# A change to a kernel

A Trainium2 kernel in raw Bass. Each change is traced through the code before it is run; then its result is given, and at the end why.

## The inputs

From the reference program:

~~~python
D_MODEL = 1024
BATCH = 1
SEQ = 512
DEPTH = 1
HEAD_DIM = 64
N_HEADS_A = 8
N_HEADS_B = 8
N_HEADS = N_HEADS_A + N_HEADS_B
D_A = N_HEADS_A * HEAD_DIM
D_B = N_HEADS_B * HEAD_DIM
D_MIX = D_A + D_B
N_IDX_HEADS = 4
IDX_DIM = 64
TOPK_MAX = 256
DIL_PATTERNS = ((128, 1), (512, 4), (2048, 16))
BLOCK = 128
N_BUCKETS = 32
MAX_DISTANCE = 128
EPS = 1e-6
SPLITS = (D_A, D_A, D_A, D_A, N_IDX_HEADS * IDX_DIM, IDX_DIM, N_IDX_HEADS, D_B, D_B, D_B, D_B)
D_IN = sum(SPLITS)
N_HEADS_2 = 8
N_KV = 2
GROUP = N_HEADS_2 // N_KV
ROT_DIM = HEAD_DIM // 4
ROPE_THETA = 500000.0
CMP_BLOCK = 32
CMP_STRIDE = 16
CMP_HIDDEN = 4 * HEAD_DIM
SEL_BLOCK = 64
SEL_TOPK = 16
WINDOW = 512
Q_BLOCK = 128
N_NSA_BRANCHES = 3
ATTN_WIDTH = N_HEADS_2 * HEAD_DIM
KV_WIDTH = N_KV * HEAD_DIM
POOL_WIDTH = 512
POOL_WINDOWS = (2, 4, 8, 16)
POOL_GROUP = POOL_WIDTH // len(POOL_WINDOWS)
D_FF = 4 * D_MODEL
IN_WIDTH = sum(IN_SIZES)
NEG_INF = -1e30
FORCE_SCORE = 1e4
_drawn_inputs = setup_inputs
def setup_inputs(seed=0):
    out = dict(first_inputs(seed))
    for name, value in second_inputs(seed + 1).items():
        if name != "x":
            out[name + "_2"] = value
    return out
def setup_inputs(seed=0):
    import zlib
    import numpy as np
    out = dict(_drawn_inputs(seed))
    spreads = {}
    factors = {'norm_gain': 5.57,
     'rel_bias': 6.114,
     'q_norm_a': 8.0,
     'k_norm_a': 8.0,
     'q_norm_b': 8.0,
     'k_norm_b': 8.0,
     'cmp_pe_k_2': 64.0,
     'cmp_pe_v_2': 64.0,
     'norm_mix_2': 8.0,
     'cmp_k_w1_2': 8.0,
     'cmp_k_w2_2': 8.0,
     'cmp_v_w1_2': 8.0,
     'cmp_v_w2_2': 8.0,
     'w_branch_attn_2': 8.0,
     'pool_scale_2': 25.301,
     'norm_mlp_2': 37.083}
    for name, (base, spread) in spreads.items():
        noise = np.random.default_rng([zlib.crc32(name.encode()), seed]).standard_normal(out[name].shape)
        drawn = base * np.exp(spread * noise) if base else spread * noise
        out[name] = __import__('jax').numpy.asarray(drawn.astype(out[name].dtype))
    for name, factor in factors.items():
        out[name] = (out[name] * factor).astype(out[name].dtype)
    return out
~~~

## The kernel

This version passes the check below. Parts that the changes do not touch are left out, as marked.

~~~python
from contextlib import ExitStack
import numpy as np
import concourse.bass as bass
from concourse import mybir
F32 = mybir.dt.float32
F32R = mybir.dt.float32r
ALU = mybir.AluOpType
ACT = mybir.ActivationFunctionType
AX = mybir.AxisListType
P = 128
S = 512
D = 1024
NT = S // P
KC = D // P
HD = 64
NH = 8
# ... lines 17 to 54 left out
def shape_constants():
# ... lines 56 to 74 left out
    for g, w in enumerate(POOL_WINDOWS):
# ... lines 76 to 78 left out
    half = N_BUCKETS // 2
# ... lines 80 to 88 left out
    def cols(a, c, n, at=0, width=512):
# ... lines 90 to 95 left out
NATS = HEADED + ("kv2", "kwvg", "q2")
def weight_units(w):
    w1, w2 = w["w_in"], w["w_in_2"]
    def rows(a, c, n, u):
        return (n, [(0, n, a[2 * u * P:2 * (u + 1) * P, c:c + n].rearrange("(k p) n -> p k n", p=P))])
    def cols(a, c, n=P, at=0):
        return (at, n, a[:, c:c + n].rearrange("(k p) n -> p k n", p=P))
    def many(a, name, c, count=4):
        return [(name, e, P, [cols(a, c + P * e)]) for e in range(count)]
    def nats(a, name, c, n=512):
        return [(name, u, *rows(a, c, n, u)) for u in range(4)]
    units = []
    for name, c in zip(HEADED, (KB, QB, VB, KA, QA, VA)):
        units += nats(w1, name, c)
    kwvg = [("kwvg", u, 280, [(0, 280, w["w_kwvg"][:, 560 * u:560 * (u + 1)].rearrange("p (k n) -> p k n", n=280))]) for u in range(4)]
    units += many(w1, "zb", ZB) + many(w1, "za", ZA)
    units += nats(w2, "kv2", KV2) + kwvg + nats(w2, "q2", Q2)
    units += many(w2, "pool", POOL) + many(w2, "ga", MERGE, KC) + many(w2, "gb", MERGE + D, KC)
    branch = [[(4 * P * n, 4 * P, P, w[a][:, P * e:P * (e + 1)].rearrange("(k p) n -> p k n", p=P))
               for n, a in enumerate(("w_branch_attn_2", "w_branch_pool_2"))] for e in range(KC)]
    return units, branch
def build(nc, w, out):
    groups = weight_groups(w)
    number = {name: n for n, (name, _) in enumerate(groups)}
    units, branch = weight_units(w)
    unit_of = {(name, k): u for u, (name, k, _, _) in enumerate(units)}
    U2 = unit_of[("kv2", 0)]
    sums_kept = nc.dram_tensor("sums_kept", (NP, P, PAIR), F32).ap()
    x_kept = nc.dram_tensor("x_kept", (NT, P, D), F32).ap()
    copies = nc.dram_tensor("bias_copies", (COPIES, 2 * NH, VEC), F32).ap()
    steps1 = [(i, br, 2 * c + r) for br in ("b", "a") for c in range(4) for i in range(NT) for r in range(2)]
    steps2 = [(i, br, 2 * m + r) for i in range(NT) for m in range(NH // 2) for br in ("s", "w") for r in range(2)]
    combos = [t for t, (i, br, h) in enumerate(steps1) if br == "a" and i > 0]
    NS = len(steps1)
    HALF = NS // 2
    FILL1 = [(g, c) for g in ("zb", "za") for c in range(4)]
    FILL2 = [("gb", e) for e in range(2, 8)]
    fill1 = [(m * 7 // 8, FILL1[m // KC], m % KC) for m in range(KC * len(FILL1))]
    GB2_FRONT = 3
    fill2 = [(m - GB2_FRONT if m < 32 else 32 + (m - 32) * 4 // 3 if m < 44 else 2 * m - 40, FILL2[m // KC], m % KC)
             for m in range(GB2_FRONT, KC * len(FILL2))]
    filled = {tile: t for t, tile, k in fill1 if k == KC - 1}
    LOW1 = {1: unit_of[("zb", 3)], **{filled[tile] + 2: unit_of[tile] + HI_UNITS for tile in FILL1 if unit_of[tile] + HI_UNITS < U2}}
    SILU_STEP = [filled[FILL1[2 * n + 1]] for n in range(4)]
# ... lines 140 to 145 stand in the diff
    A1 = [("qi", 0), ("qi", 1), ("ki", 0)]
    LAST_ORDER = {g: (2, 3, 1, 0) if g == "va" else range(NT) for g in HEADED}
    A1 += [(g, i) for g in HEADED for i in LAST_ORDER[g]]
    A1_DENSE = len(A1)
    A1 += FILL1
    A2 = [(g, i) for g in ("kv2", "kwvg", "q2") for i in range(NT)]
    A2 += [("pool", g) for g in range(4)]
    A2 += [("hidk", 0), ("hidv", 0)]
    A2 += [("ga", e) for e in range(4)]
    A2 += [("kcmp", 0), ("vcmp", 0)]
    A2 += [tile for g in range(4) for tile in (("ga", 4 + g), ("pm", g))]
    A2 += [("gb", e) for e in range(2)]
    A2_DENSE = len(A2)
    A2 += FILL2
    A3 = [("ff", c) for c in range(DFF // P)]
    AT = {tile: n for n, tile in enumerate(A1 + A2 + A3)}
    BRANCH = [(0, 1), (1, 1), (0, 0), (1, 0)] + [(e, n) for e in range(2, KC) for n in (1, 0)]
    branch_last = {e: max(BRANCH.index((e, 0)), BRANCH.index((e, 1))) for e in range(KC)}
    A1_END, A2_END = len(A1), len(A1) + len(A2)
    T1 = [("rsb", 0), ("wi", 0)] + [("qk", g, i) for g in ("kb", "qb", "ka", "qa") for i in range(NT)]
    for t in range(0, NS + 4, 2):
        if t % NH == 2 and t >= 18:
            T1 += [("mx", (t - 18) // NH)]
        T1 += [("pt", t - 2 + n) for n in range(2) if 2 <= t < NS + 2]
    T1 += [("mx", NS // NH - 1)]
    T2 = [("h2", i, c) for i in range(NT) for c in range(2)]
    T2 += [("kv", n, g) for n in range(3) for g in range(G2)]
    T2 += [("q2", c) for c in range(2)]
    T2 += [("kcT", 0)] + [("ec", n) for n in range(2)]
    T3 = [("pt", NS + u) for u in range(NS)]
    T3 += [("h3", i, c) for i in range(NT) for c in range(2)]
    TT = {tile: n for n, tile in enumerate(T1 + T2 + T3)}
    with ExitStack() as ctx:
        def sb(name, shape):
            return ctx.enter_context(nc.sbuf_tensor(name, shape, F32))
        def sem(name):
            return ctx.enter_context(nc.semaphore(name))
        bank = [ctx.enter_context(nc.psum_tensor(f"bank{b}", [P, 512], F32)) for b in range(8)]
        x = sb("x", [P, NT, D])
        x_at = nc.sbuf_base - 4 * NT * D
        hT_at = nc.sbuf_base
        hT = sb("hT", [P, KC * 512])
        wring_at = nc.sbuf_base
        wring = sb("wring", [P, (RAW_UNITS + HI_UNITS) * UNIT + KC * S])
# ... lines 190 to 198 left out
        def region(n, at=None):
            if at is not None:
# ... lines 201 to 211 left out
        spans = {1: slice(0, 256), 2: slice(256, 640), 3: slice(640, 1152)}
# ... lines 213 to 278 left out
        h_tmp = {"h2": [qk1[:, 1, 3, m, :] for m in (0, 3)], "h3": ptmp}
# ... lines 280 to 314 left out
        qk1_half = half("qk1_half", 2 * 4 * 4 * S, ("arena", 0))[:, :].rearrange("p (b c m s) -> p b c m s", b=2, c=4, m=4)
# ... lines 316 to 320 left out
        Q_HI, Q_LO, K_HI, K_LO = range(4)
        OUTS, MIX_HI, MIX_LO = Q_HI, Q_LO, K_HI
        mix_place = lambda k: (0, k - 4) if k >= 4 else (1, k)
        def wo_raw(n, k, count=1):
            if n == 0:
                return v1["vb"][:, k:k + count, :] if k < 4 else qk1[:, 0, k - 4:k - 4 + count, K_LO, :]
            return strips[:, k:k + count, :] if k < 4 else qk1[:, 0, k - 4:k - 4 + count, OUTS, :]
        def wo_low_of(n, k, count=1):
            if n == 0:
                return vb_half[:, k:k + count, :] if k < 4 else qk1_half[:, 0, k - 4:k - 4 + count, K_LO, :]
            return st_half[:, k:k + count, :] if k < 4 else qk1_half[:, 0, k - 4:k - 4 + count, OUTS, :]
        def wo_high_of(n, k, count=1):
            if n == 1 and k < 4:
                return sp_half[:, k:k + count, :]
            if n == 1:
                return za_half[:, k - 4:k - 3, :] if k < 6 else qk1_half[:, 1, 2:3, (K_LO, OUTS)[k % 2], :]
            return zb_half[:, k:k + count, :] if k < 4 else qk1_half[:, 1, (k - 4) // 2:(k - 4) // 2 + 1, (K_LO, OUTS)[k % 2], :]
# ... lines 338 to 343 left out
        w_hi = [half(f"w_hi{n}", D, ("arena", at)) for n, at in enumerate(unit_at)]
        w_lo = [half(f"w_lo{n}", D, ("arena", at + D)) for n, at in enumerate(unit_at)]
        ring3 = lambda m: m % 3 if m else 3
        s_hi = [half(f"s_hi{n}", PAIR, ("arena", at)) for n, at in enumerate((20576, 16384, 18528, 22624))]
# ... lines 348 to 350 left out
        f_hi = [half(f"f_hi{n}", D, at) for n, at in enumerate(f_at)]
        f_lo = [half(f"f_lo{n}", D, at) for n, at in enumerate(f_low_at)]
# ... lines 353 to 421 left out
        a_free = sem("a_free")
        t_full = sem("t_full")
        t_free = sem("t_free")
        r_full = sem("r_full")
# ... lines 426 to 435 left out
        mixed_lo_done = sem("mixed_lo_done")
# ... lines 437 to 442 left out
        o_free = sem("o_free")
# ... lines 444 to 468 left out
        wo_lo_done = sem("wo_lo_done")
# ... lines 470 to 519 left out
        def last_use(name):
            if name == "block2":
                return r_full, R_OUT2
            if name[:2] == "wo" or name[:3] == "w2o":
                return r_full, (R_BRANCH if name[:2] == "wo" else R_FF) - (1 if name[-1] == "0" else 0)
        def halves(name, i, c):
            return KC + 2 * NT * ("h2", "h3").index(name) + 2 * i + c
# ... lines 527 to 538 left out
        def _(sp):
# ... lines 540 to 546 left out
            def load_branch(e):
                sp.wait_ge(a_full, A2_END)
                if e >= 3:
                    sp.wait_ge(r_full, R_BRANCH + branch_last[e - 3] + 1)
# ... lines 551 to 587 left out
            for n, (name, parts) in enumerate(groups):
# ... lines 589 to 602 left out
                if name == "block2":
                    for u in range(U2 + RAW_UNITS, len(units)):
# ... lines 605 to 609 left out
                        if u == U2 + 5:
                            sp.wait_ge(zeroed, 1)
                            for m, a in enumerate(("cmp_k_w2_2", "cmp_v_w2_2")):
# ... lines 613 to 672 left out
            for order, i in enumerate((2, 3, 0, 1)):
                for n in range(2):
                    if (i, n) == (1, 1):
                        continue
# ... lines 677 to 688 left out
        def _(pe):
            mm = nc.tensor.matmul
            def a_bank(tile):
                n = AT[tile]
                if n >= 2:
                    pe.wait_ge(a_free, n - 1)
# ... lines 695 to 700 left out
            def three(b, weights, cols, act, rows, weights_first, start, stop):
                (w_high, w_low), (a_high, a_low) = weights, act
                for n, (wt, a) in enumerate(((w_high, a_high), (w_high, a_low), (w_low, a_high))):
                    lhs, rhs = wt[:, cols], a[:, rows]
                    if not weights_first:
                        lhs, rhs = rhs, lhs
                    last = mm(b, lhs, rhs, start=(start and n == 0), stop=(stop and n == 2))
                return last
            def unit(u):
                return u_hi[u % HI_UNITS], u_lo[u % RAW_UNITS]
            def nat_unit(name, k, width=512, tiles=range(NT), behind=None):
                u = unit_of[(name, k)]
                pe.wait_ge(u_lo_done, u + 1)
                for i in tiles:
                    if k == 0:
                        if name == "kb":
                            pe.wait_ge(a_free, min(i, 2) + 1)
                        elif name == "kv2":
                            pe.wait_ge(h_lo_done, halves("h2", i, 1) + 1)
                            pe.wait_ge(r_free, R_BRANCH - NT + i + 1)
                        else:
                            pe.wait_ge(a_free, AT[(NATS[NATS.index(name) - 1], i)] + 1)
                    for c in range(2):
                        last = three(bank[i][:, 0:width], unit(u), slice(c * width, (c + 1) * width), (h_hi, h_lo),
                                     slice((2 * k + c) * S + i * P, (2 * k + c) * S + (i + 1) * P), False,
# ... lines 726 to 730 left out
                    if behind is not None:
                        behind(k, i)
            def t_unit(name, e, chunks=range(KC), width=P):
# ... lines 734 to 737 left out
                for k in chunks:
                    last = three(bank[AT[(name, e)] % 2][0:width, :], unit(u), slice(k * width, (k + 1) * width), (h_hi, h_lo),
                                 slice(k * S, (k + 1) * S), True, k == 0, k == KC - 1)
# ... lines 741 to 763 left out
            for k in range(KC):
                pe.wait_ge(first_lo_done, k + 1)
                pe.wait_ge(h_lo_done, k + 1)
                for m, width in enumerate((P, P, HD + IDX_HEADS)):
                    cols = slice(m * P, m * P + width)
                    last = three(bank[m][0:width, :], (first_hi[:, k, :], first_lo[:, k, :]), cols, (h_hi, h_lo),
                                 slice(k * S, (k + 1) * S), True, k == 0, k == KC - 1)
# ... lines 771 to 781 left out
            rows = lambda h: slice((h % 2) * HD, (h % 2) * HD + HD)
            def index_products(i, c):
# ... lines 784 to 790 left out
                for n, (q, k) in enumerate(((qi_hi, ki_hi), (qi_hi, ki_lo), (qi_lo, ki_hi))):
# ... lines 792 to 796 left out
            def index_weights():
                pe.wait_ge(a_free, AT[("ki", 0)] + 1)
# ... lines 799 to 803 left out
            INDEX_AT = {1: (0, 2), 2: (0, 2), 3: (0, 1)}
            def behind_kb(k, i):
                if (k, i) == (0, 2):
                    index_weights()
                if k > 0 and i in INDEX_AT[k]:
                    index_products(k, INDEX_AT[k].index(i))
            for k in range(4):
                nat_unit("kb", k, tiles=(3, 0, 1, 2) if k == 0 else range(NT), behind=behind_kb)
            for g, done in zip(HEADED[1:], ("kb", "qb", None, "ka", "qa")):
                for k in range(4):
                    nat_unit(g, k, tiles=LAST_ORDER[g] if k == 3 else range(NT))
                    if done is not None and k in (1, 2):
                        turn_heads(done, 2 * k - 2)
                        turn_heads(done, 2 * k - 1)
            pe.wait_ge(a_free, AT[("va", 3)] + 1)
            def pair1(t):
                for n, (q, k) in enumerate(((Q_HI, K_HI), (Q_HI, K_LO), (Q_LO, K_HI))):
                    for u in (t, t + 1):
                        i, br, h = steps1[u]
                        m = "ba".index(br)
                        last = mm(bank[2 + u % 2][:, 0:(i + 1) * P], qk1_half[rows(h), m, h // 2, q, i * P:(i + 1) * P],
                                  qk1_half[rows(h), m, h // 2, k, 0:(i + 1) * P], start=(n == 0), stop=(n == 2))
                        if n == 2:
                            last.then_inc(s_full, 1)
            def turn1(u):
                pe.wait_ge(e_done, u + 1)
                b = t_bank(("pt", u))
                for j in range(steps1[u][0] + 1):
                    last = nc.tensor.transpose(b[:, j * P:(j + 1) * P], logits1[u % 4][:, j * P:(j + 1) * P], ident)
                last.then_inc(t_full, 1)
            def value1(u):
                i, br, h = steps1[u]
                o, at = u // NH, u % NH * HD
                pe.wait_ge(t_free, TT[("pt", u)] + 1)
                if u % NH == 0 and o >= 2:
                    pe.wait_ge(o_free, o - 1)
                for j in range(i + 1):
                    last = mm(bank[6 + o % 2][:, at:at + HD], probsT1[u % 2][:, j * P:(j + 1) * P],
                              v1["v" + br][:, j, h * HD:(h + 1) * HD], start=(j == 0), stop=(j == i))
                last.then_inc(pv_done, 1)
            def mixed_transposes(o):
                pe.wait_ge(o_free, o + 1)
                b = t_bank(("mx", o))
# ... lines 847 to 852 stand in the diff
                if t == HALF:
                    pe.wait_ge(t_free, TT[("qk", "qa", 3)] + 1)
                if t < NS:
                    if t >= 2:
                        pe.wait_ge(l_done, t)
# ... lines 858 to 863 stand in the diff
                    if 2 <= t < NS + 2:
# ... lines 865 to 875 stand in the diff
                        ready(i, n)
                        r = r0 + 2 * i + n
                        if r >= 4:
                            pe.wait_ge(r_free, r - 3)
                        for k in range(KC):
# ... lines 881 to 900 stand in the diff
            for k in range(2):
                nat_unit("kv2", k, tiles=[NT - 1])
            for k in range(2, 4):
                nat_unit("kv2", k)
            for k in range(4):
                nat_unit("kwvg", k, 280)
            for k in range(4):
                nat_unit("q2", k)
            pe.wait_ge(a_free, AT[("kwvg", NT - 1)] + 1)
            for n in range(4):
                if n == 2:
                    pe.wait_ge(rope_done, 1)
                for g in range(G2):
                    b = t_bank(("kv", n, g)) if n < 3 else bank[6 + g]
                    for i in range(NT):
                        last = nc.tensor.transpose(b[:, i * P:(i + 1) * P],
                                                   dup[:, n, i, g, :, :].rearrange("p r d -> p (r d)"), ident)
                    last.then_inc(t_full if n < 3 else side_full, 1)
                t_unit("pool", n)
            pe.wait_ge(t_free, TT[("kv", 1, G2 - 1)] + 1)
            for m, name in enumerate(("ck", "cv")):
                pe.wait_ge(ckv_in[m], 16 * 8)
                b = a_bank((("hidk", "hidv")[m], 0))
                for c in range(2):
                    for j in range(16):
                        last = mm(b[:, 64 * c:64 * c + G2 * NC], ckv[name][:, j, c * P:(c + 1) * P],
                                  blk[m][:, :, :, j].rearrange("p g c -> p (g c)"), start=(j == 0), stop=(j == 15))
                last.then_inc(a_full, 1)
            pe.wait_ge(rope_done, 2)
            for c in range(4):
                if c >= 2:
                    pe.wait_ge(side_free, c - 1)
                b = t_bank(("q2", c)) if c < 2 else bank[4 + c]
                for i in range(NT):
                    last = nc.tensor.transpose(b[:, i * P:(i + 1) * P], q2[:, i * 512 + c * P:i * 512 + (c + 1) * P], ident)
                last.then_inc(t_full if c < 2 else side_full, 1)
            for e in range(4):
                t_unit("ga", e)
            pe.wait_ge(small2_in, 48)
            pe.wait_ge(a_free, AT[("hidv", 0)] + 1)
            b = a_bank(("kcmp", 0))
            for g in range(G2):
                for m in range(2):
                    last = mm(b[0:NC, g * HD:(g + 1) * HD], hidk[:, m, g, 0:NC], ccw[:, 0, m, :], start=(m == 0), stop=(m == 1))
# ... lines 945 to 951 left out
            for e in range(4, 8):
# ... lines 953 to 961 left out
                three(a_bank(("pm", e - 4))[:, :], (poolw_hi, poolw_lo), slice((e - 4) * P, (e - 3) * P), (uT_hi, uT_lo),
                      slice((e - 4) * S, (e - 3) * S), True, True, True).then_inc(a_full, 1)
# ... lines 964 to 966 left out
            for i in range(NT):
                for m in range(NH // 2):
                    at = (i % 2 * NH + 2 * m) * NCP
                    k = slice(m // 2 * 2 * NCP, (m // 2 + 1) * 2 * NCP)
                    for s, (q, kc) in enumerate(((q2T_hi, kcT_hi), (q2T_hi, kcT_lo), (q2T_lo, kcT_hi))):
# ... lines 972 to 984 left out
            pe.wait_ge(a_free, AT[("vcmp", 0)] + 1)
# ... lines 986 to 992 left out
            def pair2(t):
                for n, (q, k) in enumerate(((q2T_hi, kT2_hi), (q2T_hi, kT2_lo), (q2T_lo, kT2_hi))):
# ... lines 995 to 1007 left out
            def value2(t):
# ... lines 1009 to 1014 left out
                if t % NH == 0:
                    pe.wait_ge(o_free, NS // NH + o - 1)
                for j in range(i + 1):
                    for part in (pt_hi, pt_lo):
                        last = mm(bank[6 + o % 2][:, at:at + 256], v2_both[:, "sw".index(br), j, h // GROUP, :, :].rearrange("p m d -> p (m d)"),
                                  part[n][:, 256 * j:256 * (j + 1)], start=(br == "s" and j == 0 and part is pt_hi),
                                  stop=(br == "w" and j == i and part is pt_lo))
                last.then_inc(pv_done, 2)
            R = 2 * NT
            def branch_product(at, chunks=range(4)):
# ... lines 1025 to 1029 left out
                for k in chunks:
                    last = three(bank[(2 * NT + at) % 4][:, :], (br_hi[e % 3], br_lo[e % 3]), slice((4 * n + k) * P, (4 * n + k + 1) * P),
                                 act, slice(k * S, (k + 1) * S), True, k == 0, k == 3)
                if chunks[-1] == 3:
                    last.then_inc(r_full, 1)
            for t in range(0, NS + 6, 2):
# ... lines 1036 to 1045 left out
                if t == NS:
                    pe.wait_ge(a_free, A2_END)
# ... lines 1048 to 1061 left out
            def product2(b, i, n, k):
                if i == 0 and n == 0:
                    pe.wait_ge(m_lo_done, k + 1)
                return three(b, (w2o_hi[n], w2o_lo[n]), slice(k * 512, (k + 1) * 512), (m_hi[k], m_lo[k]),
                             slice(i * P, (i + 1) * P), False, k == 0, k == KC - 1)
            h3 = lambda i: h_transposes("h3", xn3, 2 * NT, [i])
            residual(R, ready2, product2, h3)
            R += 2 * NT
            def ff_tile(c, first, end):
                for k in range(KC):
                    last = three(bank[AT[("ff", c)] % 2][:, first:end], (w_hi[ring3(c)], w_lo[ring3(c)]), slice(k * P, (k + 1) * P),
                                 (h_hi, h3_lo), slice(k * S + first, k * S + end), True, k == 0, k == KC - 1)
# ... lines 1074 to 1090 left out
            pe.wait_ge(a_free, A2_END + NF - 2)
            def product(m, t, b, tokens, cols, start, stop, low=0):
                w = (s_hi[m % 4], s_lo[pair_place(m)])
                f = (f_hi[f_place(m)], f_lo[f_place(m)])
                token = slice(tokens + t * P, tokens + (t + 1) * P)
                high, lows = slice(cols, cols + S), slice(low + cols, low + cols + S)
# ... lines 1097 to 1099 left out
            def first_of(m, q, t):
                b = bank[(2 * q + 2 + t) % 8][:, :]
                return product(m, t, b, D // 4 * (2, 0, 1, 3)[q], S * (3, 0, 1, 2)[q], m == 0, m == NP - 1)
            def second_of(m, q, t):
                b = bank[2 * q + 2 + t][:, :]
                return product(m, t, b, D // 4 * q, S * (1, 2, 0)[q], m == NP, m == 2 * NP - 1, S)
            for m in range(NP - 2):
                pe.wait_ge(f_lo_done, m + 1)
                for q in range(4):
                    if m == 0 and q == 3:
                        pe.wait_ge(a_free, A2_END + NF)
# ... lines 1111 to 1145 left out
        def _(act):
# ... lines 1147 to 1151 left out
            def take(tile):
# ... lines 1153 to 1197 left out
                elif kind == "vcmp":
                    for r in range(4):
                        rows = slice(NCP * r, NCP * r + NCP)
# ... lines 1201 to 1213 left out
                last.then_inc(a_free, 1)
# ... lines 1215 to 1228 left out
            def head_high(g, i):
# ... lines 1230 to 1235 left out
                run(qk1_half[:, "ba".index(g[1]), :, Q_HI if g[0] == "q" else K_HI, i * P:(i + 1) * P],
# ... lines 1237 to 1246 left out
            def branch_high(e):
# ... lines 1248 to 1250 left out
                if e >= 3:
                    act.wait_ge(r_full, R_BRANCH + branch_last[e - 3] + 1)
# ... lines 1253 to 1258 left out
            def squares(base, r0, i):
                act.wait_ge(ss_done, base + i)
                act.wait_ge(r_free, r0 + 2 * (i + 1))
# ... lines 1262 to 1304 left out
            for g, done in zip(HEADED, (None, "kb", "qb", None, "ka", "qa")):
                for k in range(3):
                    high(unit_of[(g, k)] + HI_UNITS)
                    if g == "kb":
                        for h in range(IDX_HEADS):
                            index_relu(k + 1, h)
                    if done is not None and k > 0:
                        head_high(done, 2 * k - 2)
                        head_high(done, 2 * k - 1)
                for i in LAST_ORDER[g]:
                    take((g, i))
                high(unit_of[(g, 3)] + HI_UNITS)
                if g[0] != "v":
                    head_root(g)
            def mixed_high(o):
                act.wait_ge(t_free, TT[("mx", o)] + 1)
                at, c = mix_place(MIXED[o])
                run(qk1_half[:, at, c, MIX_HI, :], zT[:, MIXED[o], :], ACT.Copy).then_inc(mixed_hi_done, 1)
            def wo_high(m):
                n, k, count = WO[m]
                act.wait_ge(wo_in[2 * n + k // 4], 16)
                if m == 0:
                    act.wait_ge(mixed_lo_done, 4)
                if (n, k) == (0, 5):
                    act.wait_ge(t_full, TT[("mx", 4)] + 1)
                if (n, k) == (0, 7):
                    act.wait_ge(t_full, TT[("mx", 5)] + 1)
                if n == 1 and k in (4, 5):
                    act.wait_ge(mixed_lo_done, k + 1)
                if (n, k) == (1, 7):
                    act.wait_ge(t_full, TT[("mx", 6)] + 1)
                if n == 1 and k < 4:
                    act.wait_ge(l_done, HALF + NH * (3 if k < 2 else 4))
                run(wo_high_of(n, k, count), wo_raw(n, k, count), ACT.Copy).then_inc(wo_hi_done, 1)
            def silu(tile):
                act.wait_ge(a_free, AT[tile] + 1)
                z = zT[:, (0 if tile[0] == "za" else 4) + tile[1], :]
                run(z, z, ACT.Silu).then_inc(z_done, 1)
            for t in range(NS):
                exps(t, steps1, 0, den, logits1)
                if t - 2 in SILU_STEP:
                    for n in range(2):
                        silu(FILL1[2 * SILU_STEP.index(t - 2) + n])
                if t + 2 in LOW1:
                    high(LOW1[t + 2])
                if t % NH == 3 and t >= 19:
                    mixed_high((t - 19) // NH)
# ... lines 1352 to 1360 stand in the diff
            for i in range(NT):
                if i >= 1:
                    input_high("h2", i - 1)
                squares(NT, 0, i)
            input_high("h2", NT - 1)
            nc.scalar.preload_act_table(ACT.Sigmoid)
            def split_high(m):
                if m < 4:
                    n = TT[("kv", 2, m)] if m < 2 else 0
                    act.wait_ge(*((t_full, n + 1) if m < 2 else (side_full, m - 1)))
                    run(kT2_hi[:, m, :], bank[4 + n % 2 if m < 2 else 4 + m][:, :], ACT.Copy).then_inc(qk2_hi_done, 1)
                else:
                    c = m - 4
                    n = TT[("q2", c)] if c < 2 else 0
                    act.wait_ge(*((t_full, n + 1) if c < 2 else (side_full, c + 1)))
                    run(q2T_hi[:, c, :], bank[4 + n % 2 if c < 2 else 4 + c][:, :], ACT.Copy, scale=SCALE).then_inc(qk2_hi_done, 1)
            for tile in A2[:A2_DENSE]:
                kind, i = tile
                if tile in (("pool", 2), ("pool", 3)):
                    for m in range(2):
                        split_high(2 * (i - 2) + m)
                if tile == ("ga", 0):
                    for m in range(4, 8):
                        split_high(m)
                    act.wait_ge(x_out, 16 * NT)
                    for n, br in enumerate("sw"):
                        act.wait_ge(a_free, AT[("kv2" if br == "s" else "kwvg", NT - 1)] + 1)
                        run(v2_both[:, n, :, :, 0, :], v2[br].rearrange("p i (g d) -> p i g d", g=G2), ACT.Copy).then_inc(v2_hi_done, 1)
                if kind == "hidk":
                    act.wait_ge(zeroed, 1)
                if tile == ("ga", 7):
                    act.wait_ge(t_free, TT[("kcT", 0)] + 1)
                    run(kcT_hi[:, :], kcT.rearrange("p g r c -> p (g r c)"), ACT.Copy).then_inc(kc_hi_done, 1)
                if tile == ("ga", 4):
                    act.wait_ge(small2_in, 48)
                    run(poolw_hi[:, :], poolw.rearrange("p g d -> p (g d)"), ACT.Copy).then_inc(pool_hi_done, 1)
                    for g in range(4):
                        act.wait_ge(pooled, g + 1)
                        run(uT_hi[:, g * S:(g + 1) * S], uT[:, g, :], ACT.Copy).then_inc(pool_hi_done, 1)
                if tile == ("gb", 0):
                    for n in range(2):
                        act.wait_ge(cl_done, n + 1)
                        run(ec_of[n], ec_of[n], ACT.Exp).then_inc(ce_done, 1)
# ... lines 1404 to 1426 left out
            def low_rows(o):
                act.wait_ge(pv_done, NS + NH * (o + 1))
                if o >= 1:
                    act.wait_ge(o_free, NS // NH + o)
# ... lines 1431 to 1461 left out
            for e in range(KC):
                if e + 3 < KC:
                    branch_high(e + 3)
                n, c = e // 4, slice(UNIT * (e % 4), UNIT * (e % 4 + 1))
# ... lines 1466 to 1568 left out
        def _(dve):
            v = nc.vector
            count = [0]
            def step(ins):
                count[0] += 1
                ins.then_inc(dve_step, 1)
                dve.wait_ge(dve_step, count[0])
            def norm(base, i, xn):
                dve.wait_ge(sq_done, base + i + 1)
                step(v.reciprocal(rs[:, base + i:base + i + 1], rs[:, base + i:base + i + 1]))
                if i >= 2:
                    dve.wait_ge(t_full, TT[("h2" if base == NT else "h3", i - 2, 1)] + 1)
                v.tensor_scalar(xn[:, i % 2, :], x[:, i, :], rs[:, base + i:base + i + 1], None, ALU.mult).then_inc(xn_done, 1)
            def head_sum(g, i):
                m = NT * ("kb", "qb", "ka", "qa").index(g) + i
                dve.wait_ge(a_free, AT[(g, i)] + 1)
# ... lines 1585 to 1592 left out
            def head_low(g, i):
# ... lines 1594 to 1596 left out
                place = qk1_half[:, "ba".index(g[1]), :, :, i * P:(i + 1) * P]
# ... lines 1598 to 1609 left out
            def take_halves(name, i, factor, lo):
                tmps = [h_tmp[name][c].rearrange("p (k s) -> p k s", k=4) for c in range(2)]
                for c in range(2):
# ... lines 1613 to 1616 left out
                    by = zT[:, 4 * c:4 * c + 4, i * P:(i + 1) * P] if factor is None else \
# ... lines 1618 to 1624 left out
            def add_x(r0, i, halves_of=range(2)):
                for n in halves_of:
                    r = r0 + 2 * i + n
                    dve.wait_ge(r_full, r + 1)
                    xs = x[:, i, n * 512:(n + 1) * 512]
                    v.tensor_tensor(xs, xs, bank[r % 4][:, :], ALU.add).then_inc(r_free, 1)
            def qi_low(c):
                dve.wait_ge(qi_hi_done, c + 1)
                dve.wait_ge(a_free, AT[("qi", c)] + 1)
# ... lines 1634 to 1656 left out
            dve.wait_ge(a_free, AT[("ki", 0)] + 1)
# ... lines 1658 to 1686 left out
            def search(count):
                for _ in range(count):
# ... lines 1689 to 1693 left out
            for g, done in zip(HEADED[1:], ("kb", "qb", None, "ka", "qa")):
                counts = per_slot[g]
                if done is not None:
# ... lines 1697 to 1699 left out
                if done is not None:
                    head_invert(done)
                search(counts[0])
                for k in range(3):
                    low(unit_of[(g, k)] + HI_UNITS)
                    if done is not None and k > 0:
# ... lines 1706 to 1718 left out
            def finish1(o):
# ... lines 1720 to 1723 left out
                v.tensor_tensor(by_head(qk1[:, o // 4, o % 4, OUTS, :]), by_head(bank[6 + o % 2][:, :]),
                                gr.unsqueeze(2).to_broadcast([P, NH, HD]), ALU.mult).then_inc(o_free, 1)
            def mix(o):
                n = TT[("mx", o)]
                k = MIXED[o]
# ... lines 1729 to 1731 left out
            def gate_rows(tile):
# ... lines 1733 to 1736 left out
                v.tensor_tensor(z[:, 3 * P:S], bank[n % 2][:, 3 * P:S], rs_row[1], ALU.mult).then_inc(a_free, 1)
            def mixed_low(o):
                k = MIXED[o]
                at, c = mix_place(k)
                dve.wait_ge(mixed_hi_done, o + 1)
                v.tensor_tensor(qk1_half[:, at, c, MIX_LO, :], zT[:, k, :], qk1_half[:, at, c, MIX_HI, :].bitcast(F32), ALU.subtract)\
                    .then_inc(mixed_lo_done, 1)
            def wo_low(m):
                n, k, count = WO[m]
                dve.wait_ge(wo_hi_done, m + 1)
                v.tensor_tensor(wo_low_of(n, k, count), wo_raw(n, k, count), wo_high_of(n, k, count).bitcast(F32), ALU.subtract)\
                    .then_inc(wo_lo_done, 1)
            dve.wait_ge(strips_b_in, 16 * P // COPIES)
            for t in range(0, NS + 4, 2):
                for u in (t, t + 1):
                    if u < NS:
                        n = (steps1[u][0] + 1) * P
                        b = bias1(u)
                        dve.wait_ge(s_full, u + 1)
                        if u >= 4:
                            dve.wait_ge(t_full, TT[("pt", u - 4)] + 1)
                        v.tensor_tensor_reduce(logits1[u % 4][:, 0:n], bank[2 + u % 2][:, 0:n], b, -1.0, BIG, ALU.add, ALU.min,
                                               negm[:, u:u + 1]).then_inc(l_done, 1)
                if t >= 18 and t % NH == 2:
                    mix((t - 18) // NH)
                for u in (t - 2, t - 1):
                    if 0 <= u < NS:
                        k = TT[("pt", u)]
                        n = (steps1[u][0] + 1) * P
                        dve.wait_ge(t_full, k + 1)
                        if u >= 2:
                            dve.wait_ge(pv_done, u - 1)
                        v.tensor_copy(probsT1[u % 2][:, 0:n], bank[4 + k % 2][:, 0:n]).then_inc(t_free, 1)
                for f, tile, k in fill1:
                    if f in (t, t + 1) and k == KC - 1:
                        gate_rows(tile)
                if t == 0:
                    for i in range(1, NT):
                        v.tensor_scalar(mask_of[i], score_of[i], TAKEN, NEG, ALU.not_equal, ALU.mult).then_inc(masks_done, 1)
                if t >= 10 and t % NH == 2:
                    finish1((t - 10) // NH)
                if t >= 20 and t % NH == 4:
                    mixed_low((t - 20) // NH)
                for u in (t, t + 1):
                    if u in LOW1:
                        low(LOW1[u])
                    if u - 2 in WO_HIGH:
                        wo_low(WO_HIGH[u - 2])
# ... lines 1785 to 1792 stand in the diff
            dve.wait_ge(x_in, 16 * NT)
            for i in range(NT):
                add_x(0, i, [0])
                if i >= 1:
                    take_halves("h2", i - 1, V_G2, h_lo)
                add_x(0, i, [1])
                norm(NT, i, xn2)
                if i < 2:
                    low(U2 + 2 + i)
            take_halves("h2", NT - 1, V_G2, h_lo)
            for u in range(4, 11):
                low(U2 + u)
            def rope(view, heads, cos, sin, n=P, tiles=NT):
                x1, x2 = view[:, :, :, 0:ROT], view[:, :, :, ROT:2 * ROT]
                size = tiles * heads * ROT
                tmp = [r[0:n, 0:size].rearrange("p (i h d) -> p i h d", i=tiles, h=heads) for r in rope_tmp]
                v.tensor_tensor(tmp[0], x1, cos, ALU.mult)
                v.tensor_tensor(tmp[1], x2, sin, ALU.mult)
                v.tensor_tensor(tmp[2], x2, cos, ALU.mult)
                step(v.tensor_tensor(tmp[3], x1, sin, ALU.mult))
                v.tensor_tensor(x1, tmp[0], tmp[1], ALU.subtract)
                return v.tensor_tensor(x2, tmp[2], tmp[3], ALU.add)
            def angles(at, heads):
                return consts[:, at:at + NT * ROT].rearrange("p (i d) -> p i d", i=NT).unsqueeze(2).to_broadcast([P, NT, heads, ROT])
            dve.wait_ge(a_free, AT[("kwvg", NT - 1)] + 1)
            dve.wait_ge(consts_in, 32)
            for m in (2, 3):
                last = rope(dup[:, m, :, :, :, :].rearrange("p i g r d -> p i (g r) d"), 4, angles(C_COS, 4), angles(C_SIN, 4))
                if m == 2:
                    step(last)
            last.then_inc(rope_done, 1)
            dve.wait_ge(rope_done, 1)
            for u in range(11, 13):
                low(U2 + u)
            for m in range(2):
                pe_at = (V_PEK, V_PEV)[m]
                for g in range(G2):
                    n = TT[("kv", m, g)]
                    dve.wait_ge(t_full, n + 1)
                    for half in range(2):
                        rows = slice(half * HD, (half + 1) * HD)
                        src = bank[4 + n % 2][rows, 16 * half:16 * half + NC * 16].rearrange("p (c j) -> p c j", j=16)
                        pos = small[rows, pe_at:pe_at + 16].unsqueeze(1).to_broadcast([HD, NC, 16])
# ... lines 1836 to 1847 left out
            dve.wait_ge(a_free, AT[("q2", NT - 1)] + 1)
# ... lines 1849 to 1867 left out
            dve.wait_ge(a_free, AT[("kcmp", 0)] + 1)
# ... lines 1869 to 1874 left out
            for n, br in enumerate("sw"):
# ... lines 1876 to 1881 left out
            for r in range(2):
                rows = slice(r * HD, (r + 1) * HD)
# ... lines 1884 to 1922 left out
            def collect2(o):
# ... lines 1924 to 1928 left out
                for r in range(2):
                    v.tensor_tensor(turned[r * HD:(r + 1) * HD, :].rearrange("p (m s) -> p m s", m=2), cut(bank[6 + o % 2][0:HD, :], r),
                                    cut(lo_rows, r), ALU.add).then_inc((turned_done, o_free)[r], 1)
                dve.wait_ge(turned_done, o + 1)
                dve.wait_ge(o_free, NS // NH + o + 1)
# ... lines 1934 to 1982 left out
            for at, (e, n) in enumerate(BRANCH):
                dve.wait_ge(r_full, R + at + 1)
# ... lines 1985 to 1988 left out
                if n == 1:
                    continue
# ... lines 1991 to 1994 left out
                n, c = e // 4, slice(UNIT * (e % 4), UNIT * (e % 4 + 1))
# ... lines 1996 to 2035 left out
            def add(b, i, n, op, seen=None):
                if seen is not None:
# ... lines 2038 to 2080 left out
            for n, i in enumerate((2, 0, 3, 1)):
# ... lines 2082 to 2101 left out
        def _(pool):
# ... lines 2103 to 2132 left out
            for c, t in enumerate(combos):
# ... lines 2134 to 2141 left out
            pool.wait_ge(r_full, R_BRANCH)
# ... lines 2143 to 2151 left out
            for n, width in enumerate(POOL_WINDOWS):
                pool.wait_ge(a_free, AT[("pool", n)] + 1)
# ... lines 2154 to 2165 left out
            for u, (i, br, h) in enumerate(steps2):
# ... lines 2167 to 2171 left out
                if u in (3, 5, 7, 9):
                    n = (u - 3) // 2
                    pool.wait_ge(a_free, AT[("pm", n)] + 1)
# ... lines 2175 to 2180 left out
            def side_totals(j):
                pool.wait_ge(a_free, AT[("ff", 2 * j + 1)] + 1)
# ... lines 2183 to 2234 left out
            for n, i in enumerate((2, 0, 3, 1)):
# ... lines 2236 to 2267 left out
~~~

## The check

Each version is built for the chip and then run in the instruction-level simulator with its race detector on. The run must end, and the outputs must be finite and agree with the reference within bounds. A version can fail by a data race, a semaphore race, a deadlock, NaN or inf, wrong values, a read of memory that it has not written, or a refusal by the build. The simulator fills memory that was never written with NaN and refuses most reads of bytes that still belong to an earlier tile.

## Change 1, to the kernel above

~~~diff
--- before.py
+++ after.py
@@ -140,6 +140,7 @@
     WO = [(0, 0, 2), (0, 2, 2), (0, 4, 1), (0, 5, 1), (0, 6, 1), (0, 7, 1)] + [(1, k, 1) for k in (4, 5, 6, 7, 0, 1, 2, 3)]
     WO_HIGH = {46: 0, 48: 1, 50: 2, 53: 3, 55: 4, 60: 5, 62: 6}
     MIXED = [4, 5, 6, 7, 0, 1, 2, 3]
+    ROW_AT = {58: ((0, 0),), 60: ((0, 1),), 62: ((0, 2),), 64: ((0, 4), (0, 5)), 66: ((0, 3), (1, 0))}
     ROUNDS = TOPK // 8 * (NT - 1)
     GB_HIGH = {9 * n + 7: unit_of[("gb", 6 + n)] for n in range(2)}
     BRANCH_HIGH = {59: 0, 62: 1}
@@ -847,6 +848,28 @@
                 for i in range(NT):
                     last = nc.tensor.transpose(b[:, i * P:(i + 1) * P], qk1[:, o // 4, o % 4, OUTS, i * P:(i + 1) * P], ident)
                 last.then_inc(t_full, 1)
+            def product1(b, i, n, j):
+                k = MIXED[j]
+                at, c = mix_place(k)
+                return three(b, (wo_high_of(n, k)[:, 0, :], wo_low_of(n, k)[:, 0, :]), slice(0, 512),
+                             (qk1_half[:, at, c, MIX_HI, :], qk1_half[:, at, c, MIX_LO, :]), slice(i * P, (i + 1) * P),
+                             False, j == 0, j == KC - 1)
+            def row1(n, j):
+                k = MIXED[j]
+                if j == 0:
+                    pe.wait_ge(a_free, A1_END)
+                pe.wait_ge(mixed_lo_done, j + 1)
+                pe.wait_ge(wo_lo_done, [m for m, (half, c, count) in enumerate(WO) if half == n and c <= k < c + count][0] + 1)
+                return product1(bank[n][:, :], 0, n, j)
+            def first_row():
+                mixed_transposes(NS // NH - 1)
+                row1(0, 6)
+                for j in (1, 2):
+                    row1(1, j)
+                row1(0, 7).then_inc(r_full, 1)
+                for j in range(3, KC):
+                    last = row1(1, j)
+                last.then_inc(r_full, 1)
             pe.wait_ge(t_free, TT[("qk", "qb", 3)] + 1)
             pe.wait_ge(rel_free, IDX_HEADS * (NT - 1))
             for t in range(0, NS + 4, 2):
@@ -858,6 +881,8 @@
                     pair1(t)
                     fill(fill1, t)
                     fill(fill1, t + 1)
+                for n, j in ROW_AT.get(t, ()):
+                    row1(n, j)
                 if t % NH == 2 and t >= 18:
                     mixed_transposes((t - 18) // NH)
                 for n in range(2):
@@ -865,11 +890,11 @@
                         turn1(t - 2 + n)
                     if 4 <= t:
                         value1(t - 4 + n)
-            mixed_transposes(NS // NH - 1)
-            pe.wait_ge(a_free, A1_END)
-            pe.wait_ge(o_free, NS // NH)
-            def residual(r0, ready, product, then):
+            def residual(r0, ready, product, then, first_row=None):
                 for i in range(NT):
+                    if i == 0 and first_row is not None:
+                        first_row()
+                        continue
                     for n in range(2):
                         if n == 1 and i >= 1:
                             then(i - 1)
@@ -881,20 +906,7 @@
                             last = product(bank[r % 4][:, :], i, n, k)
                         last.then_inc(r_full, 1)
             h2 = lambda i: h_transposes("h2", xn2, NT, [i])
-            def ready1(i, n):
-                if i == 0 and n == 0:
-                    pe.wait_ge(wo_lo_done, 6)
-            def product1(b, i, n, j):
-                k = MIXED[j]
-                at, c = mix_place(k)
-                if i == 0 and n == 0:
-                    pe.wait_ge(mixed_lo_done, j + 1)
-                if i == 0 and n == 1:
-                    pe.wait_ge(wo_lo_done, 7 + j)
-                return three(b, (wo_high_of(n, k)[:, 0, :], wo_low_of(n, k)[:, 0, :]), slice(0, 512),
-                             (qk1_half[:, at, c, MIX_HI, :], qk1_half[:, at, c, MIX_LO, :]), slice(i * P, (i + 1) * P),
-                             False, j == 0, j == KC - 1)
-            residual(0, ready1, product1, h2)
+            residual(0, lambda i, n: None, product1, h2, first_row)
             nat_unit("kv2", 0, tiles=[0, 1, 2])
             h2(NT - 1)
             nat_unit("kv2", 1, tiles=[0, 1, 2])
@@ -1352,9 +1364,10 @@
                 if t in WO_HIGH:
                     wo_high(WO_HIGH[t])
             mixed_high(6)
-            wo_high(7)
+            for m in range(7, 10):
+                wo_high(m)
             mixed_high(7)
-            for m in range(8, 14):
+            for m in range(10, 14):
                 wo_high(m)
             for u in range(HI_UNITS):
                 high(U2 + u)
@@ -1785,8 +1798,9 @@
             mixed_low(6)
             wo_low(7)
             mix(7)
+            wo_low(8)
             mixed_low(7)
-            for m in range(8, 14):
+            for m in range(9, 14):
                 wo_low(m)
             for u in range(2):
                 low(U2 + u)
~~~

### Trace

1. The hunks, in order.
 - H1: `ROW_AT`, a table from loop step `t` to (n, j) pairs.
 - H2: `product1`, `row1` and `first_row` are defined ahead of the step loop. `row1` touches banks 0 and 1, the `qk1_half` mixed halves, the `wo` halves, and the semaphores `a_free`, `mixed_lo_done`, `wo_lo_done`; `first_row` adds `r_full` and calls `mixed_transposes(7)`.
 - H3: the step loop calls `row1` before `mixed_transposes`.
 - H4: the trailing `mixed_transposes(7)` and the waits on `a_free` and `o_free` go. `residual` takes `first_row` and skips i = 0.
 - H5: `ready1` and the old `product1` with its waits go.
 - H6: ACT runs `wo_high(8)` and `wo_high(9)` before `mixed_high(7)`.
 - H7: DVE runs `wo_low(8)` between `mix(7)` and `mixed_low(7)`.

2. Is every product of row 0 issued once, with start first and stop last? `steps1` has 2·4·4·2 entries, so NS = 64, and `range(0, NS + 4, 2)` ends at 66; every key of `ROW_AT` is visited. For n = 0 the order of j is 0, 1, 2 (t = 58, 60, 62), 4, 5 (64), 3 (66), then 6 and 7 in `first_row`. For n = 1 it is 0 (66), 1, 2, then 3 to 7. Both begin with j = 0 and end with j = 7, eight products each. `start=(start and n == 0)` gives one start per bank. The PSUM page of the Trainium skill says a first matmul clears the bits of its own 2 KiB bank only, so open groups in banks 0 and 1 survive matmuls to banks 2 to 7.

3. Are banks 0 and 1 idle from t = 58? `fill1` puts m at step m·7//8, so m = 63 falls at 55 and is issued at PE t = 54. `gate_rows` for ("za", 3) runs on DVE at t = 54 and ends in `.then_inc(a_free, 1)`. `row1(n, 0)` has `pe.wait_ge(a_free, A1_END)`, the total over A1. No A2 tile is issued before the residual, so the count cannot be met by others. `pair1` uses `bank[2 + u % 2]`, turns use 4 and 5, values 6 and 7. The `a_free` wait closes this.

4. Is each weight half named correctly? WO indices: (0,0..1)=0, (0,2..3)=1, (0,4)=2, (0,5)=3, (0,6)=4, (0,7)=5, (1,4)=6, (1,5)=7, (1,6)=8, (1,7)=9, (1,0..3)=10..13. MIXED gives k = 4, 5, 6, 7, 0, 1, 2, 3 for j = 0..7. Waits on `wo_lo_done`: (0,0) 3, (0,1) 4, (0,2) 5, (0,4) and (0,5) 1, (0,3) 6, (0,6) and (0,7) 2; n = 1: 7, 8, 9, 10, 11 to 14. The comprehension's `half`, `c`, `count` stay inside it. `wo_low` waits `wo_hi_done, m + 1`, and `mixed_low` waits `mixed_hi_done, o + 1`, so each low count carries the high half too. Both low counters are incremented by DVE alone, in queue order.

5. Does a PE wait in the loop depend on later PE work? DVE runs `wo_low` two steps behind: counts 3, 4, 5 come at u = 52, 55, 57, count 6 at 62, count 7 at 64. `mixed_low(o)` runs at t = 20 + 8o, so `mixed_lo_done` is 6 at t = 60.
 - PE t = 58, 60, 62: counts 3, 4, 5 come from DVE t = 52, 54, 56. ACT's `wo_high(3)` at 53 needs the turn of "mx" 4, issued at PE t = 50. No cycle.
 - PE t = 64: `mixed_lo_done` 5 and 6 are needed. Count 6 needs `mixed_high(5)` (ACT t = 59), which needs `mix(5)` (DVE t = 58), which needs "mx" 5, issued at PE t = 58. DVE t = 60 also wants `s_full` 62, turns 58 and 59 and `pv_done` 58, all issued by PE t = 60. Closes.
 - PE t = 66: `wo_lo_done` 6 from DVE t = 62, and 7 from DVE t = 64. DVE t = 64 wants turns 62 and 63 and `pv_done` 62, met by PE t = 64, where `value1(60)` and `value1(61)` stand. ACT `wo_high(6)` at 62 wants `mixed_lo_done` 5. The DMA behind `wo_in[3]` is left out, but ACT t = 62 and DVE t = 64 stood behind it before the change as well.

6. Does the tail lock? PE t = 66 issues "mx" 6 and `value1(62)`, `value1(63)`. DVE t = 66 does `mix(6)` and `finish1(7)`, giving `o_free` 8. `first_row` opens with `mixed_transposes(7)`, waiting `o_free` 8. ACT: `mixed_high(6)` waits `mix(6)`; `wo_high(7)` wants `mixed_lo_done` 6; `wo_high(8)` wants only its DMA; `wo_high(9)` wants "mx" 6 turned. None needs `mix(7)`. DVE: `mixed_low(6)`, `wo_low(7)`, `mix(7)` (needs "mx" 7, already issued), `wo_low(8)`, `mixed_low(7)`, which waits ACT's `mixed_high(7)`, which waits `mix(7)`. PE's `row1(0, 6)` wants `mixed_lo_done` 7; (1,1) and (1,2) want 8 and 9; (0,7) wants 8; then 10 to 14. Every need lies earlier on its queue.

7. Do the moved `wo_high(8)` and `wo_high(9)` overwrite something live? They write `qk1_half[1, 2, K_LO]` and `[1, 2, OUTS]`. K_LO of pair c = 2 in branch a was last read by `pair1` for u up to 55; ACT has passed `exps(63)`, behind `l_done`. OUTS was read by the turn of "mx" 6, and `act.wait_ge(t_full, TT[("mx", 6)] + 1)` is kept. `mixed_high(7)` writes c = 3, disjoint. Closed.

8. Can early operands be overwritten between t = 58 and the last row? The mixed places are Q_LO and K_HI, (0, c) for o = 0 to 3 and (1, c) for o = 4 to 7. The `wo_high` targets after ACT t = 58 are OUTS of (1, 1), K_LO and OUTS of (1, 2), the `za` slices 0 and 1, and `sp_half`. `wo_high(6)` and `wo_high(7)` overwrite `za` slices only after `mixed_lo_done` 5 and 6, when `zT[0]` and `zT[1]` have been consumed. The same data already had to live until row i = 3. Closed.

9. Removed waits. `o_free` 8 is inside `mixed_transposes(7)`; `a_free` A1_END is in `row1`. For i ≥ 1 the new `product1` waits for nothing, but `first_row` has already made PE wait for `mixed_lo_done` 8 and `wo_lo_done` 14. Banks 2 and 3 for r = 2 and 3: `o_free` 8 comes after all of DVE's `l_done` reads. Rows r ≥ 4 keep `r_free, r - 3`.

10. `r_full`: `row1(0, 7).then_inc` gives 1 for bank 0, the last `row1` of n = 1 gives 2 for bank 1, so `add_x` reads `bank[r % 4]` after the right group. Totals stay at two per row, so constants built on R hold. The TensorE page states that matmuls complete in program order, so interleaving n = 1 products ahead of (0,7) is harmless. `then(i - 1)` still first runs at i = 1. The later `residual(R, ready2, product2, h3)` uses the default `None`.

11. No fault found. The riskiest new access is the read of weight and mixed halves inside the step loop at t = 64 and 66; `pe.wait_ge(mixed_lo_done, j + 1)` and the `wo_lo_done` wait close it, and step 5 shows both are met by earlier work. The forecast is a pass; what remains open is the omitted DMA code.

Verdict before the run: it passes the check (chance of passing: 88 in 100).

### Result

The version passed the check. It also gave the right result on a Trainium2 chip.

## Why change 1 passed

A near version deadlocked:

~~~text
DeadlockException: Deadlock detected!
simulate(): machine quiescent with 13 timeline(s) still parked — deadlock:
  Core 0: PE waits for DVE, DVE waits for PE.
  Core 0: PE is stuck at I-2561 (Matmult, kernel.py:709): wo_lo_done (Sem205) is 8 and must be >= 9. DVE I-9403 (TensorTensor, kernel.py:1759) would add 1, but comes 3 instructions after I-9398, where DVE is stuck; 5 more instructions would add to it.
  Core 0: DVE is stuck at I-9398 (EventSemaphore, just before kernel.py:1743): t_full (Sem153) is 89 and must be >= 90. PE I-2584 (Matmult, kernel.py:850) would add 1, but comes 19 instructions after I-2561, where PE is stuck; 91 more instructions would add to it.
[cut]
~~~

From that version to this one:

~~~diff
--- before.py
+++ after.py
@@ -141,6 +141,5 @@
     WO_HIGH = {46: 0, 48: 1, 50: 2, 53: 3, 55: 4, 60: 5, 62: 6}
     MIXED = [4, 5, 6, 7, 0, 1, 2, 3]
-    ROW_AT = {58: ((0, 0),), 60: ((0, 1),), 62: ((0, 2),), 64: ((0, 3), (0, 4)), 66: ((0, 5), (1, 0))}
-    ROW_FIRST = 1
+    ROW_AT = {58: ((0, 0),), 60: ((0, 1),), 62: ((0, 2),), 64: ((0, 4), (0, 5)), 66: ((0, 3), (1, 0))}
     ROUNDS = TOPK // 8 * (NT - 1)
     GB_HIGH = {9 * n + 7: unit_of[("gb", 6 + n)] for n in range(2)}
@@ -864,11 +863,12 @@
                 return product1(bank[n][:, :], 0, n, j)
             def first_row():
-                for j in range(ROW_FIRST, 6):
+                mixed_transposes(NS // NH - 1)
+                row1(0, 6)
+                for j in (1, 2):
                     row1(1, j)
-                mixed_transposes(NS // NH - 1)
-                for n in range(2):
-                    for j in (6, 7):
-                        last = row1(n, j)
-                    last.then_inc(r_full, 1)
+                row1(0, 7).then_inc(r_full, 1)
+                for j in range(3, KC):
+                    last = row1(1, j)
+                last.then_inc(r_full, 1)
             pe.wait_ge(t_free, TT[("qk", "qb", 3)] + 1)
             pe.wait_ge(rel_free, IDX_HEADS * (NT - 1))
@@ -1365,7 +1365,8 @@
                     wo_high(WO_HIGH[t])
             mixed_high(6)
-            wo_high(7)
+            for m in range(7, 10):
+                wo_high(m)
             mixed_high(7)
-            for m in range(8, 14):
+            for m in range(10, 14):
                 wo_high(m)
             for u in range(HI_UNITS):
@@ -1798,6 +1799,7 @@
             wo_low(7)
             mix(7)
+            wo_low(8)
             mixed_low(7)
-            for m in range(8, 14):
+            for m in range(9, 14):
                 wo_low(m)
             for u in range(2):
~~~

The tightest place is `first_row`. `row1(1, 2)` has k = 6, WO index 8, so PE waits for `wo_lo_done` 9. That count comes from DVE's `wo_low(8)`, which stands behind `mix(7)`, and `mix(7)` needs the "mx" 7 transposes from PE. T1 has 2 + 16 + 64 + 8 = 90 entries with ("mx", 7) last, so `mix(7)` needs `t_full` 90.

The line that keeps it right is `mixed_transposes(NS // NH - 1)` as the first line of `first_row`: PE issues tile 90 before any wait above 7 on `wo_lo_done`.

The near version ran `row1(1, j)` for j = 1 to 5 before that call. Its message matches: PE holds at `wo_lo_done` 8, needing 9; DVE holds at `t_full` 89, needing 90, with the adding PE instruction I-2584 19 places behind the stuck I-2561. DVE's I-9403, 3 places behind its stuck wait, would have added the 9.

Moving `wo_high(8)`, `wo_high(9)` and `wo_low(8)` earlier would not alone have cured it, since `wo_low(8)` still follows `mix(7)` (not run). The rule comes from the code's queue orders and the message: a wait must not stand ahead of the instruction that its producer needs.

The trace in hindsight. Step 6 decided it: it opens `first_row` with `mixed_transposes(7)`, notes that `mix(7)` needs "mx" 7 "already issued", and finds every need earlier on its queue. The step counts, waits and WO indices recount correctly. Step 7 leans on "behind `l_done`" inside `exps`, whose body is left out; the DMA loads behind `wo_in` are also left out, as step 5 and the last step say. The simulator pass settles those doubts for the check, and the chip run gave the right result.

To carry over. When PE work is moved ahead of a transpose that another engine waits for, list each moved wait's producer and check whether it stands behind that engine's wait for the transpose.
